# A change to a kernel

A Trainium2 kernel in raw Bass. Each change is traced through the code before it is run; then its result is given, and at the end why.

## The inputs

From the reference program:

~~~python
D_MODEL = 1024
BATCH = 1
SEQ = 256
DEPTH = 2
EPS = 1e-6
PLE_DIM = 256
N_BRANCHES = 4
CONV_CH = 512
CONV_K = 31
SSM_HEADS = 8
SSM_HEAD_DIM = 64
SSM_INNER = SSM_HEADS * SSM_HEAD_DIM
SSM_GROUPS = 2
SSM_STATE = 64
SSM_CONV = 5
SSM_CONV_CH = SSM_INNER + 2 * SSM_GROUPS * SSM_STATE
SSM_CHUNK = 128
ATT_PATTERNS = ((128, 1), (512, 4), (2048, 16))
ATT_GROUPS = len(ATT_PATTERNS)
ATT_HEADS = 8
ATT_HEAD_DIM = 64
ATT_WIDTH = ATT_HEADS * ATT_HEAD_DIM
REL_BUCKETS = 32
REL_MAX_DIST = 1024
FNET_GROUPS = 4
FNET_GROUP_DIM = 128
FNET_WIDTH = FNET_GROUPS * FNET_GROUP_DIM
FFN_DIM = 2816
N_EXPERTS = 8
TOP_K = 2
EXPERT_DIM = 3584
ATT_IN_COLS = 3 * ATT_GROUPS * ATT_WIDTH
CONV_IN_COLS = 2 * CONV_CH
SSM_IN_COLS = SSM_INNER + SSM_CONV_CH + 2 * SSM_HEADS
FNET_IN_COLS = FNET_WIDTH
OFF_CONV = ATT_IN_COLS
OFF_SSM = OFF_CONV + CONV_IN_COLS
OFF_FNET = OFF_SSM + SSM_IN_COLS
IN_COLS = OFF_FNET + FNET_IN_COLS
kernel_name = 'hybrid_parallel_mixer_encoder'
~~~

The reference program's inputs, by name, type and shape:

~~~text
x: float32 [1, 256, 1024]
p: float32 [2, 1, 256, 256]
rel_bias: float32 [32, 24]
norm_mix: float32 [2, 1024]
w_in: float32 [2, 1024, 7440]
conv_dw: float32 [2, 31, 512]
conv_dw_b: float32 [2, 512]
conv_ln_g: float32 [2, 512]
conv_ln_b: float32 [2, 512]
conv_out: float32 [2, 512, 1024]
ssm_conv_w: float32 [2, 5, 768]
ssm_conv_b: float32 [2, 768]
ssm_a_log: float32 [2, 2, 8]
ssm_dt_bias: float32 [2, 2, 8]
ssm_d: float32 [2, 8]
ssm_norm: float32 [2, 512]
ssm_out: float32 [2, 512, 1024]
attn_out: float32 [2, 512, 1024]
fnet_out: float32 [2, 512, 1024]
w_gate: float32 [2, 4, 1024, 1024]
b_gate: float32 [2, 4, 1024]
w_out: float32 [2, 1024, 1024]
norm_ffn: float32 [2, 1024]
ffn_w1: float32 [1, 1024, 2816]
ffn_w3: float32 [1, 1024, 2816]
ffn_w2: float32 [1, 2816, 1024]
moe_router: float32 [1, 1024, 8]
moe_w1: float32 [1, 8, 1024, 3584]
moe_w3: float32 [1, 8, 1024, 3584]
moe_w2: float32 [1, 8, 3584, 1024]
ple_gate: float32 [2, 1024, 1024]
ple_proj: float32 [2, 256, 1024]
final_norm: float32 [1024]
~~~

## The kernel

This version passes the check below. Parts that the changes do not touch are left out, as marked.

~~~python
from contextlib import ExitStack
import math
import numpy as np
import concourse.bass as bass
from concourse import mybir
F32 = mybir.dt.float32
F32R = mybir.dt.float32r
I32 = mybir.dt.int32
U32 = mybir.dt.uint32
ACT = mybir.ActivationFunctionType
ALU = mybir.AluOpType
AX_X = mybir.AxisListType.X
P = 128
D_MODEL = 1024
SEQ = 256
# ... lines 16 to 18 left out
N_BRANCHES = 4
CONV_CH, CONV_K = 512, 31
SSM_HEADS, SSM_HEAD_DIM, SSM_GROUPS, SSM_STATE, SSM_CONV = 8, 64, 2, 64, 5
SSM_INNER = SSM_HEADS * SSM_HEAD_DIM
SSM_CONV_CH = SSM_INNER + 2 * SSM_GROUPS * SSM_STATE
ATT_PATTERNS = ((128, 1), (512, 4), (2048, 16))
ATT_GROUPS, ATT_HEADS, ATT_HEAD_DIM = 3, 8, 64
ATT_WIDTH = ATT_HEADS * ATT_HEAD_DIM
# ... lines 27 to 30 left out
OFF_CONV = 3 * ATT_GROUPS * ATT_WIDTH
OFF_SSM = OFF_CONV + 2 * CONV_CH
# ... lines 33 to 36 left out
TT = SEQ // P
CT = CONV_CH // P
XT = SSM_CONV_CH // P
# ... lines 40 to 43 left out
BLK = 2048
RING = 6
COLS = BLK // KT
# ... lines 47 to 49 left out
MIX_ROUNDS = 10
# ... lines 51 to 53 left out
PASS_ROUNDS = 3 * EXP_CHUNKS // RING
# ... lines 55 to 59 left out
UNIT = BLK // 2
SLOTS = 6
DENSE_UNITS, PASS_UNITS = 6 * DENSE_CHUNKS, 6 * EXP_CHUNKS
DENSE_BLOCKS = 3 * DENSE_CHUNKS
# ... lines 64 to 79 left out
_CONSTS = (("ident", P), ("upto", P), ("from", P), ("before", P), ("ones", P), ("slots", P),
# ... lines 81 to 87 left out
FNET, CONV, SSM, ATT = range(4)
BRANCH_OF = (3, 1, 2, 0)
N_PROJ = 59
# ... lines 91 to 94 left out
T_XBC, T_Z, T_DT, T_FN, T_V = 8, 14, 18, 19, 23
T_Q = T_V + 12
HB = N_BRANCHES // 2
LATE_BLOCKS = HB * BRANCH_BLOCKS + 4
EARLY_BLOCKS = 17
# ... lines 100 to 106 stand in the diff
AK = SEQ + 2 * P
BK = TT * SEQ + 2 * P
DUALS = HP * TT
HEAD_ROWS = ATT_GROUPS * 2 * SEQ
def trunk_program(nc, x, wm, wd, we, wp, pk_in, cst_in, onehot, relb, out):
    ctx = ExitStack()
    with ctx:
        def sb(name, shape, dt=F32):
            return ctx.enter_context(nc.sbuf_tensor(name, shape, dt))
        def sem(name):
            return ctx.enter_context(nc.semaphore(name))
        scratch = nc.dram_tensor("bias_rows", [ATT_HEADS, ATT_GROUPS, 2 * SEQ], F32)
        with nc.sbuf_tensor("ring", [P, RING, BLK], F32) as ring:
# ... lines 120 to 131 stand in the diff
        gt = sb("gt", [P, 2, SEQ])
        with nc.sbuf_tensor("gate_high_c", [P, UNIT], F32R) as ghc:
            pass
        xbcp = sb("xbcp", [P, XT, SEQ + 2 * SPAD])
        with nc.sbuf_tensor("gate_high_b", [P, UNIT], F32R) as ghb:
            pass
# ... lines 138 to 145 left out
        def msb(name, shape, dt=F32):
            return mixers.enter_context(nc.sbuf_tensor(name, shape, dt))
# ... lines 148 to 151 left out
        v = msb("v", [P, TT, ATT_GROUPS * ATT_WIDTH])
        ex = msb("ex", [P, 2, 6, P])
        mm_ = msb("mm", [P, 2, 6, P])
        sc = msb("sc", [P, SSM_GROUPS, 6, P])
# ... lines 156 to 164 left out
        ast = msb("ast", [P, 2, 4])
        with nc.sbuf_tensor("mix_high", [P, KT, SEQ], F32R) as mhi:
            pass
        bias0 = msb("bias0", [P, 2, BK])
        xbc = msb("xbc", [P, XT, SEQ])
        ybr = msb("ybr", [P, N_BRANCHES * CT, SEQ])
        def view(buf, lo, shape, pattern, **sizes):
            n = int(np.prod(shape))
            flat = buf if len(buf.shape) == 2 else buf.rearrange("p a b -> p (a b)") if len(buf.shape) == 3 \
                else buf.rearrange("p a b c -> p (a b c)")
            return flat[:, lo:lo + n] if pattern == "p c -> p c" else flat[:, lo:lo + n].rearrange(pattern, **sizes)
        cv = view(cvfa[:, :], 0, [CT, SEQ], "p (c t) -> p c t", c=CT)
        fa = view(cvfa[:, :], CT * SEQ, [2, TT, 2 * P], "p (a t c) -> p a t c", a=2, t=TT)
        cvx = view(glu_a[:, :, :, :], 0, [CT, SEQ], "p (c t) -> p c t", c=CT)
        ys = view(glu_s[:, :, :, :], 0, [TT, SSM_INNER], "p (t c) -> p t c", t=TT)
        ysq = view(dg[:, :, :], 0, [SSM_INNER], "p c -> p c")
        csr = ysq[0:SSM_HEADS, :]
        fu = ybr[:, 0:CT, :]
        z = view(ybr[:, :, :], 2 * CT * SEQ, [TT, SSM_INNER], "p (t c) -> p t c", t=TT)
        xs = view(ybr[:, :, :], 3 * CT * SEQ, [TT, SSM_INNER], "p (t c) -> p t c", t=TT)
# ... lines 185 to 191 stand in the diff
        wlo = sb("wlo", [P, SLOTS, UNIT], F32R)
        mlo = sb("mix_low", [P, KT, SEQ], F32R)
        hhi = sb("hhi", [P, 2, 2, SEQ], F32R)
# ... lines 195 to 209 left out
        ybr_flat = ybr[:, :, :].rearrange("p c t -> p (c t)")
# ... lines 211 to 213 left out
        ps = ctx.enter_context(nc.psum_tensor("ps", [P, 8 * 512], F32))
        def bank(b, lo=0, n=512):
            return ps[:, 512 * b + lo:512 * b + lo + n]
        def par(name, i=0, n=1):
            return pk[:, AT[name] + i:AT[name] + i + n]
        def con(name, i=0, n=P):
            return cst[:, CAT[name] + i:CAT[name] + i + n]
# ... lines 221 to 237 left out
        s_pj = sem("proj_tile_ready")
        s_pf = sem("proj_tile_copied")
# ... lines 240 to 270 left out
        s_ybs = sem("ssm_branch_ready")
# ... lines 272 to 275 left out
        s_am = sem("neg_max_ready")
        s_e = sem("probs_ready")
        s_t = sem("probs_transposed")
# ... lines 279 to 287 stand in the diff
        s_bm = sem("mix_tile_ready")
        s_wo = sem("w_out_tile_ready")
        s_th = sem("late_unit_hi")
# ... lines 291 to 349 left out
        def mixer_used(l, j):
            if j < PROJ_BLOCKS:
                return s_pj, l * N_PROJ + (2 * j + 2 + (1 if j >= 9 else 0))
            if j < MIX_BLOCKS - LATE_BLOCKS:
                b, k = divmod(j - PROJ_BLOCKS, BRANCH_BLOCKS)
# ... lines 355 to 357 left out
            return s_wl, 2 * block + (2 - 2 * RING)
        def ple_used(l, j):
            return (s_pp, l + 1) if j == PLE_BLOCKS - 1 else (s_ul, l * PLE_UNITS + 2 * j + 2)
# ... lines 361 to 367 stand in the diff
            return 2 * j + 2 + (1 if j >= 9 else 0)
        def tile_w(j, half):
            return [ring[:, j % RING, k * COLS + half * P:k * COLS + half * P + P] for k in range(KT)]
        block = ctx.enter_context(nc.Block())
        @block.sync
        def _(sp):
# ... lines 374 to 382 left out
            for l in range(DEPTH):
# ... lines 384 to 391 left out
                def first_used(j):
                    at = MIX_ROUNDS * RING - RING + j
                    return mixer_used(l, at) if at < MIX_BLOCKS else None
# ... lines 395 to 405 left out
                else:
# ... lines 407 to 415 left out
                    def finish(n):
                        at = DENSE_BLOCKS + n * PASS_ROUNDS * RING
                        for j in range(FIRST_BLOCKS, RING):
                            skip_block(sp, j, split_used(at + j))
                        load_ple(1, lambda j: split_used(at + RING + j) if j < FIRST_BLOCKS else None)
# ... lines 421 to 433 left out
        def _(pe):
            def chain(dst, lhs, rhs):
                for k, (a, b) in enumerate(zip(lhs, rhs)):
                    m = pe.matmul(dst, a, b, start=k == 0, stop=k == len(lhs) - 1)
                return m
            def norm_sum(k, j):
                pe.wait_ge(s_sq, k * KT + (j + 1))
                m = pe.matmul(bank(7, 0, SEQ), con("ones"), mix[:, j, :], start=j == 0, stop=j == KT - 1,
                              skip_group_check=True)
                if j == KT - 1:
                    m.then_inc(s_ms, 1)
            def project(l):
                base = l * N_PROJ
                def room(t):
                    if t >= 4:
                        pe.wait_ge(s_pf, base + (t - 3))
                def weights(j, k, lo, n):
                    at = (k % 4) * COLS + lo
                    return (whi[:, (2 * j + k // 4) % SLOTS, at:at + n],
                            ring_lo[:, j % RING, k * COLS + lo:k * COLS + lo + n])
                def first_block():
                    for k in range(KT):
                        if k % 4 == 0:
                            pe.wait_ge(s_ed, l * (2 * EARLY_BLOCKS) + (k // 4 + 1))
                        if k % 2 == 0:
                            pe.wait_ge(s_eil, l * 4 + (k // 2 + 1))
                        for half in range(2):
                            m = three(bank(half, 0, SEQ), weights(0, k, half * P, P), (xhi[:, k, :], xlo[:, k, :]),
                                      k == 0, k == KT - 1)
                            if k == KT - 1:
                                m.then_inc(s_pj, 1)
                def product(dst, j, operands, first):
                    for k in range(KT):
                        if first and k % 4 == 0:
                            pe.wait_ge(s_ed, l * (2 * EARLY_BLOCKS) + (2 * j + k // 4 + 1))
                        m = three(dst, *operands(k), k == 0, k == KT - 1)
                    m.then_inc(s_pj, 1)
# ... lines 471 to 496 left out
                m.then_inc(s_pj, 1)
# ... lines 498 to 513 left out
            def query_key(l, t):
# ... lines 515 to 519 left out
                else:
                    pe.wait_ge(s_pf, l * N_PROJ + (T_Q + t - 3))
                for k in range(KT):
                    if k % 4 == 0 and t % 2 == 0:
                        pe.wait_ge(s_ql, l * (2 * QK_BLOCKS) + (t + k // 4 + 1))
                    at = k * COLS + t % 2 * P
# ... lines 526 to 529 left out
                m.then_inc(s_pj, 1)
            def fnet(l):
                cumsum_rows(l)
                pe.wait_ge(s_pf, l * N_PROJ + T_Q)
# ... lines 534 to 543 left out
            def fnet_tokens(l, g):
# ... lines 545 to 549 left out
                chain(bank(6 if g % 2 == 0 else 3, 0, SEQ), lhs, rhs).then_inc(s_f2, 1)
            def conv_norm(l, second):
# ... lines 552 to 555 left out
                chain(bank(3, 0, SEQ), [con("ones")] * CT, [cv[:, t, :] for t in range(CT)]).then_inc(s_lns, 1)
# ... lines 557 to 586 left out
            def cumsums(l, hh):
                for g in range(SSM_GROUPS):
                    for part in range(4):
                        d, tt = divmod(part, TT)
                        at = hh + d * SSM_HEADS + g * 4
                        m = pe.matmul(bank(g, part * P, P), dta[:, tt, at:at + 1].to_broadcast([P, P]),
                                      con("from" if d else "upto"), start=True, stop=True)
                    m.then_inc(s_r, 1)
            def head_y(l, hh):
                for g in range(SSM_GROUPS):
                    pe.wait_ge(s_mm, l * SSM_HEADS + (2 * hh + g + 1))
                    for tt, parts in enumerate((((0, 0), (5, 1)), ((4, 0), (1, 1)))):
                        lo = hh * 64 + g * 256
                        m = chain(bank(2, g * P + tt * 64, 64), [mm_[:, g, b, :] for b, _ in parts],
                                  [xs[:, s, lo:lo + 64] for _, s in parts])
                    m.then_inc(s_y, 1)
            def query_key_heads(l):
                cumsums(l, 0)
                for hh in range(SSM_HEADS // SSM_GROUPS):
                    for t in range(5):
                        query_key(l, 5 * hh + t)
                        if hh >= 2 and t == 2:
                            conv_norm(l, hh - 2)
                    head_y(l, hh)
                    if hh < SSM_HEADS // SSM_GROUPS - 1:
                        cumsums(l, hh + 1)
                for t in range(20, 24):
                    query_key(l, t)
            def ssm_out(l):
                pe.wait_ge(s_pf, l * N_PROJ + (T_Q + 22))
                scores(l, 0)
                pe.wait_ge(s_yc, l * SSM_YC + SSM_YC)
                for c in range(CT):
                    for tt in range(TT):
                        m = pe.transpose(bank(c // 2, (c % 2) * SEQ + tt * P, P), ys[:, tt, c * P:c * P + P],
                                         con("ident"))
                m.then_inc(s_yt, 1)
            def branch_tile(l, b, m_):
# ... lines 625 to 630 left out
                col = (m_ % 4) * P
                chain(bank(6 + m_ % 2, 0, SEQ),
                      [ring[:, out_j % RING, c * 512 + col:c * 512 + col + P] for c in range(CT)],
                      [ybr[:, b * CT + c, :] for c in range(CT)])
                for k in range(KT):
                    if k % 4 == 0 and m_ % 2 == 0:
                        pe.wait_ge(s_gl, l * (2 * HB * 4) + (b * KT + m_ + k // 4 + 1))
                    at = k * COLS + m_ % 2 * P
                    hi = k % 4 * COLS + m_ % 2 * P
                    m = three(bank(6 + m_ % 2, SEQ, SEQ),
                              (gate_slot(m_ // 2, k // 4)[:, hi:hi + P], ring_lo[:, j % RING, at:at + P]),
                              (xhi[:, k, :], xlo[:, k, :]), k == 0, k == KT - 1)
                m.then_inc(s_br, 1)
            def scores(l, d):
                i, tt = divmod(d, TT)
                if d:
                    pe.wait_ge(s_sb, l * UNITS + 2 * d)
                for g in range(ATT_GROUPS):
                    at, n = (0, SEQ) if g == 0 else (SEQ + (g - 1) * P, P)
                    key = 0 if g == 0 else (1 - tt) * P
                    for u in range(2):
                        m = pe.matmul(bank(4 + u, at, n),
                                      qk[64 * u:64 * u + 64, g, i, tt * P:tt * P + P],
                                      qk[64 * u:64 * u + 64, ATT_GROUPS + g, i, key:key + n], start=True, stop=True)
                m.then_inc(s_s, 1)
# ... lines 656 to 680 stand in the diff
                    transposes(l, d)
                    if d < DUALS - 1:
# ... lines 683 to 695 stand in the diff
                return pe.matmul(dst, lhs[1], rhs[0], start=False, stop=last, skip_group_check=True)
            def both(hi, lo, *at):
                return hi[at], lo[at]
            def branches(l):
                for b in range(HB, N_BRANCHES):
                    units = l * LATE_UNITS + (b - HB) * BRANCH_UNITS
                    def gate(m_):
                        pe.wait_ge(s_bm, l * (N_BRANCHES * KT) + b * KT + (m_ - 1))
                        first = m_ // 4 * 6 + (m_ % 4 // 2) * 4
                        for u in range(2):
                            pe.wait_ge(s_tl, units + (first + u + 1))
                            for k in range(4 * u, 4 * u + 4):
                                col = (k % 4) * COLS + (m_ % 2) * P
                                three(bank(4 + m_ % 4, SEQ, SEQ),
                                      both(whi, wlo, slice(None), (first + u) % SLOTS, slice(col, col + P)),
                                      both(xhi, xlo, slice(None), k), k == 0, k == KT - 1)
                    def out_part(m_):
                        for c in range(CT):
                            at = m_ // 4 * 6 + 2 + c // 2
                            pe.wait_ge(s_tl, units + (at + 1))
                            col = (c % 2) * 512 + (m_ % 4) * P
                            m = three(bank(4 + m_ % 4, 0, SEQ), both(whi, wlo, slice(None), at % SLOTS, slice(col, col + P)),
                                      both(hhi, hlo, slice(None), c // 2, c % 2), c == 0, c == CT - 1)
                        m.then_inc(s_br, 1)
# ... lines 720 to 727 stand in the diff
            def mix_out(l):
                units = l * LATE_UNITS + HB * BRANCH_UNITS
                def part(m_, first, last):
                    for k in range(first, last):
# ... lines 732 to 736 left out
                        col = (k % 4) * COLS + (m_ % 2) * P
                        m = three(bank(m_ % 4, 0, SEQ), both(whi, wlo, slice(None), OUT_SLOT[unit], slice(col, col + P)),
# ... lines 739 to 757 left out
            def dense():
                def up(c, slot, units):
                    if c is not None:
                        pe.wait_ge(s_hm, c)
                    for u in range(4):
                        pe.wait_ge(s_wl, units + (u + 1))
                        for k in (2 * u, 2 * u + 1):
                            if slot == 0 and c is None and k % 2 == 0:
                                pe.wait_ge(s_xl, u + 1)
                            for t in range(4):
                                col = (k % 2) * 512 + t * P
                                m = three(bank(t, 0, SEQ), both(whi, wlo, slice(None), (slot + u) % SLOTS,
                                                                slice(col, col + P)),
                                          both(xhi, xlo, slice(None), k), k == 0, k == KT - 1)
                        m.then_inc(s_wu, 1)
                def down(c, slot, units, par_, first=False, last=False):
                    pe.wait_ge(s_hl, c + 1)
                    for half in range(2):
                        pe.wait_ge(s_wl, units + (half + 1))
                        for m_ in range(KT):
                            m = three(bank(4 + m_ // 2, (m_ % 2) * SEQ, SEQ),
                                      both(whi, wlo, slice(None), (slot + half) % SLOTS, slice(m_ * P, m_ * P + P)),
# ... lines 780 to 793 left out
            def route():
                pe.wait_ge(s_xn, 4 * KT)
                for tt in range(TT):
                    m = chain(bank(4, tt * N_EXPERTS, N_EXPERTS), [xn[:, k, tt * P:tt * P + P] for k in range(KT)],
# ... lines 798 to 810 left out
            def experts(passes):
# ... lines 812 to 819 left out
                def up_unit(cc, u, slot, units):
                    pe.wait_ge(s_wl, units + (u + 1))
                    for k in (2 * u, 2 * u + 1):
                        col = (k % 2) * 512
# ... lines 824 to 895 left out
            def ple(l, passes):
# ... lines 897 to 906 left out
                for m_ in range(KT):
                    if m_ >= 3:
                        pe.wait_ge(s_pg, l * KT + (m_ - 2))
                    for k in range(KT):
# ... lines 911 to 915 left out
                        col = (k % 4) * COLS + (m_ % 2) * P
# ... lines 917 to 946 left out
        def _(act):
# ... lines 948 to 954 left out
            def early_high(l, j):
                if j < EARLY_BLOCKS:
                    if j >= 3:
                        act.wait_ge(s_pj, l * N_PROJ + proj_tiles(j - 3))
                    elif l:
                        act.wait_ge(s_pl, (l - 1) * KT + (2, KT, 6)[j])
                    act.wait_ge(s_loaded[j % RING], (l * LAYER0_ROUNDS + (j // RING + 1)) * 16)
                    for u in range(2):
                        act.activation(whi[:, (2 * j + u) % SLOTS, :], ring[:, j % RING, u * UNIT:u * UNIT + UNIT],
                                       ACT.Copy).then_inc(s_eh, 1)
            def project(l):
                base = l * N_PROJ
                def tile(t, dst, func=ACT.Copy, rows=(0, SEQ)):
                    act.wait_ge(s_pj, base + (t + 1))
                    act.activation(dst, bank(t % 4, *rows), func).then_inc(s_pf, 1)
                def early_highs(j):
                    early_high(l, j)
                def input_highs(first, last):
                    for k in range(first, last):
                        act.wait_ge(s_xn, l * (2 * KT) + (2 * k + 2))
                        act.activation(xhi[:, 2 * k:2 * k + 2, :], xn[:, 2 * k:2 * k + 2, :],
                                       ACT.Copy).then_inc(s_eih, 1)
# ... lines 977 to 986 left out
                for pair in range(2):
                    for c in range(2):
                        tile(4 * pair + c, glu_a[:, pair, c, :])
                    if l == 0 and pair == 1:
                        act.wait_ge(s_relT, 1)
                        act.activation(rows_sb, ps[0:ATT_HEADS, 4 * 512:7 * 512].rearrange("p (g c) -> p g c", g=3),
                                       ACT.Copy).then_inc(s_relC, 1)
# ... lines 994 to 1008 left out
                tile(T_DT, dts[:, 0, :], rows=(0, TT * DT))
# ... lines 1010 to 1013 left out
                for j in range(6):
# ... lines 1015 to 1020 left out
                    if j >= 4:
                        query_key_highs(l, EARLY_BLOCKS + j - 4)
# ... lines 1023 to 1030 stand in the diff
                for u in range(2):
                    act.activation(qk_slot(j, u), ring[:, j % RING, u * UNIT:u * UNIT + UNIT], ACT.Copy).then_inc(s_qh, 1)
            def gate_highs(l, n):
                if n >= 4 * HB:
# ... lines 1035 to 1042 left out
                for u in range(2):
                    act.activation(gate_slot(n, u), ring[:, j % RING, u * UNIT:u * UNIT + UNIT], ACT.Copy).then_inc(s_gh, 1)
# ... lines 1045 to 1048 left out
            def cumsum_rows(l):
                act.wait_ge(s_cr, l + 1)
                act.activation(csr, ps[0:SSM_HEADS, 7 * 512:8 * 512], ACT.Copy).then_inc(s_crc, 1)
            def fnet(l):
                cumsum_rows(l)
                for g in range(FNET_GROUPS):
# ... lines 1055 to 1057 left out
                    act.activation(fa[:, g % 2, :, :], bank(4 + g % 2).rearrange("p (t c) -> p t c", t=TT),
                                   ACT.Copy).then_inc(s_f1c, 1)
# ... lines 1060 to 1062 left out
            def fnet_tokens(l, g):
                act.wait_ge(s_f2, l * FNET_GROUPS + (g + 1))
                act.activation(ybr[:, FNET * CT + g, :], bank(6 if g % 2 == 0 else 3, 0, SEQ),
                               ACT.Copy).then_inc(s_f2c, 1)
            def ssm(l):
                for c in range(XT):
                    act.wait_ge(s_xc, l * (XT * SSM_CONV) + (c + 1) * SSM_CONV)
                    act.activation(xbc[:, c, :], xbc[:, c, :], ACT.Silu).then_inc(s_xa, 1)
# ... lines 1071 to 1073 left out
            def conv_silu(l):
                act.wait_ge(s_lnc, l * 5 + 5)
                for c in range(CT):
                    act.activation(ybr[:, CONV * CT + c, :], cvx[:, c, :], ACT.Silu, bias=par("ln_b", c),
                                   scale=par("ln_g", c)).then_inc(s_lna, 1)
            def query_key(l, t):
                act.wait_ge(s_pj, l * N_PROJ + (T_Q + t + 1))
                src, dst = bank(4 + t % 4, 0, SEQ), qk[:, t // HP, t % HP, :]
                if t // HP < ATT_GROUPS:
                    src = src[:, ::-1]
                if t // HP != ATT_GROUPS:
                    src = src.rearrange("p (i a) -> p a i", a=TT)
# ... lines 1086 to 1092 stand in the diff
                for part in range(4):
                    act.activation(ex[:, g, part, :], ex[:, g, part, :], ACT.Exp,
                                   bias=csn[:, part, hh + g * 4:hh + g * 4 + 1])
                act.activation(ex[:, g, 4, :], bank(g, P, P), ACT.Exp, bias=nb[:, g, 0:1])
                act.activation(ex[:, g, 5, :], bank(g, 2 * P, P), ACT.Exp, bias=nb[:, g, 1:2]).then_inc(s_ex, 1)
            def query_key_heads(l):
# ... lines 1099 to 1104 stand in the diff
                    decay(l, hh, 1)
                    for t in range(1, 4):
                        query_key(l, 5 * hh + t)
                    if hh == 3:
                        conv_root(l)
                    query_key(l, 5 * hh + 4)
# ... lines 1111 to 1116 left out
                    query_key(l, t)
                act.wait_ge(s_yt, l + 1)
                for c in range(CT):
# ... lines 1120 to 1125 stand in the diff
                act.wait_ge(s_br, n + (m_ + 1))
                act.wait_ge(s_bm, n + (m_ + 1))
                act.activation(gs[:, m_ % 2, :], bank(first_bank + m_ % banks, SEQ, SEQ), ACT.Tanh,
                               bias=half_b[:, bass.ds(b * KT + m_, 1)], scale=0.5).then_inc(s_sg, 1)
            def probs(l, d):
                for u in range(2):
                    act.wait_ge(s_am, l * UNITS + (2 * d + u + 1))
                    act.activation(sa[:, u, :], sa[:, u, :], ACT.Exp, bias=ast[:, u, 0:1],
                                   accum_out=ast[:, u, 1:2]).then_inc(s_e, 1)
            def copy_transposed(l, d):
                for u in range(2):
# ... lines 1137 to 1146 stand in the diff
                        late_first(l, 2)
                    gate(l, d // 4, 2 * d % KT + 1)
# ... lines 1149 to 1160 stand in the diff
                act.activation(whi[:, u % SLOTS if slot is None else slot, :], ring[:, j % RING, lo:lo + UNIT], ACT.Copy).then_inc(s_th, 1)
            def mix_high(l, k):
                act.wait_ge(s_bm, l * (N_BRANCHES * KT) + ((N_BRANCHES - 1) * KT + 2 * k + 4))
                act.activation(mhi[:, 2 * k:2 * k + 2, :], mix[:, 2 * k:2 * k + 2, :], ACT.Copy).then_inc(s_ih, 1)
            def late_first(l, first):
                act.wait_ge(s_s, (l + 1) * DUALS)
                for u in range(first, first + 2):
                    late_high(u, l * LAYER0_ROUNDS + HB, PROJ_BLOCKS + u // 2)
            def branches(l):
                free_after = (2, 2, 4, 4, 4, 4, 6, 6, 8, 8, 8, 8)
                for b in range(HB, N_BRANCHES):
                    done = l * (N_BRANCHES * KT) + b * KT
                    def highs_of(first, n):
                        for u in range(first, first + n):
# ... lines 1175 to 1187 stand in the diff
                        gate(l, b, m_, 4, 4)
                        gate(l, b, m_ + 1, 4, 4)
                        if m_ < 6:
# ... lines 1191 to 1210 left out
            def high(units, first, u, r, j):
                slot = (first + u) % SLOTS
                act.wait_ge(s_loaded[j % RING], (r + (j // RING + 1)) * 16)
                act.wait_ge(s_wu, units + (u + 1))
                lo = (first + u) % 2 * UNIT
                act.activation(whi[:, slot, :], ring[:, j % RING, lo:lo + UNIT], ACT.Copy).then_inc(s_wh, 1)
# ... lines 1217 to 1219 left out
            def dense():
                for k in range(4):
                    act.wait_ge(s_xn, KT + 2 * k + 2)
                    act.activation(xhi[:, 2 * k:2 * k + 2, :], xn[:, 2 * k:2 * k + 2, :], ACT.Copy).then_inc(s_xh, 1)
                highs(2, 2, 6, MIX_ROUNDS, 1)
                def chunk(c, par_, n, units, r, j, first=False):
# ... lines 1226 to 1228 left out
                    act.activation(hs[:, :, :], ps[:, 0:1024].rearrange("p (b t) -> p b t", b=2)[:, :, 0:SEQ],
# ... lines 1230 to 1233 left out
                    act.activation(hhi[:, par_, :, :], hid[:, :, :], ACT.Copy).then_inc(s_hh, 1)
# ... lines 1235 to 1243 left out
            def route():
                act.wait_ge(s_rc, RC_EXP)
                act.activation(rt[:, :, 1:2], rt[:, :, 0:1], ACT.Exp).then_inc(s_re, 1)
                for j in range(4):
                    act.wait_ge(s_xq, j + 1)
                    tt, half = j // 2, j % 2
                    act.activation(mix[:, tt * 4 + half * 2:tt * 4 + half * 2 + 2, :],
                                   bank(2 * tt + half).rearrange("p (c t) -> p c t", c=2), ACT.Copy).then_inc(s_xqc, 1)
            def experts():
                act.wait_ge(s_rr, 1)
                n_p = act.value_load(passes_sb[0:1, 0:1], min_val=N_EXPERTS, max_val=MAX_PASSES)
                def tokens(n):
                    for j in range(2):
                        act.wait_ge(s_xg, n * 2 + (j + 1))
                        act.activation(xhi[:, 4 * j:4 * j + 4, 0:P], bank(6 + j).rearrange("p (c t) -> p c t", c=4),
                                       ACT.Copy).then_inc(s_xgc, 1)
                def sums(n):
                    act.wait_ge(s_wu, n * PASS_UNITS + (DENSE_UNITS + FIRST_UNITS + SLOTS))
                    act.activation(yx[:, :], ps[:, 4 * 512:6 * 512], ACT.Copy).then_inc(s_edc, 1)
# ... lines 1263 to 1267 left out
                with act.Fori(0, n_p) as q:
# ... lines 1269 to 1271 left out
                    def chunk(k, cc, j, rr):
# ... lines 1273 to 1276 left out
                        if cc == EXP_CHUNKS - 2:
                            act.wait_ge(s_st, q + 1)
                            act.activation(sca[:, :], bank(6, 0, SEQ), ACT.Copy).then_inc(s_stc, 1)
                        act.wait_ge(s_ht, c0 + k + (1 - DENSE_CHUNKS))
                        act.activation(hhi[:, cc % 2, :, 0:P], bank(2 + cc % 2, 0, SEQ).rearrange(
                            "p (h t) -> p h t", h=2), ACT.Copy).then_inc(s_hh, 1)
# ... lines 1283 to 1297 left out
            def ple(l, n_p=None):
# ... lines 1299 to 1301 left out
                def unit(u):
# ... lines 1303 to 1310 left out
                    act.activation(whi[:, PLE_SLOT[l][u], :], ring[:, j, u % 2 * UNIT:u % 2 * UNIT + UNIT],
                                   ACT.Copy).then_inc(s_uh, 1)
                for u in range(4):
                    unit(u)
                for k in range(4):
                    act.wait_ge(s_h, l * KT + (2 * k + 2))
                    act.activation(xhi[:, 2 * k:2 * k + 2, :], h[:, 2 * k:2 * k + 2, :], ACT.Copy).then_inc(s_phh, 1)
# ... lines 1318 to 1354 left out
        def _(dve):
# ... lines 1356 to 1368 left out
            def early_low(l, j):
                for u in range(2):
                    dve.wait_ge(s_eh, l * (2 * EARLY_BLOCKS) + (2 * j + u + 1))
# ... lines 1372 to 1374 left out
            def glu_pair(l, pair):
                dve.wait_ge(s_pf, l * N_PROJ + (4 * pair + 4))
# ... lines 1377 to 1400 left out
            def conv(l, first, last):
                n = l * (CT * CONV_K)
                for op in range(first, last):
# ... lines 1404 to 1407 left out
                    col = par("conv_dw", op)
# ... lines 1409 to 1415 left out
            def ssm_conv(l, first, last):
                n = l * (XT * SSM_CONV)
                for c in range(first, last):
                    dve.wait_ge(s_pf, l * N_PROJ + (T_XBC + c + 1))
                    for tap in range(SSM_CONV):
                        col = par("ssm_w", tap * XT + c)
# ... lines 1422 to 1428 left out
            def time_steps(l):
                dve.wait_ge(s_pf, l * N_PROJ + (T_DT + 1))
# ... lines 1431 to 1492 left out
            def ssm_scores(l):
                for g in range(SSM_GROUPS):
                    dve.wait_ge(s_bc, l * 2 + (g + 1))
                    src = bank(6 + g)
                    dve.tensor_tensor(sc[:, g, 0, :], src[:, 0:P], con("upto"), ALU.mult)
                    dve.tensor_tensor(sc[:, g, 1, :], src[:, 3 * P:4 * P], con("upto"), ALU.mult)
                    dve.tensor_tensor(sc[:, g, 2, :], src[:, 0:P], con("from"), ALU.mult)
                    dve.tensor_tensor(sc[:, g, 3, :], src[:, 3 * P:4 * P], con("from"), ALU.mult)
                    dve.tensor_copy(sc[:, g, 4, :], src[:, P:2 * P])
                    dve.tensor_copy(sc[:, g, 5, :], src[:, 2 * P:3 * P]).then_inc(s_sc, 1)
            def query_key_lows(l, n):
                for i in range(n):
                    u = qk_made[0]
                    if u == 2 * QK_BLOCKS:
                        return
                    qk_made[0] = u + 1
                    j, at = EARLY_BLOCKS + u // 2, u % 2 * UNIT
                    dve.wait_ge(s_qh, l * (2 * QK_BLOCKS) + (u + 1))
                    dve.tensor_tensor(ring_lo[:, j % RING, at:at + UNIT], ring[:, j % RING, at:at + UNIT],
                                      qk_slot(j, u % 2), ALU.subtract).then_inc(s_ql, 1)
            def gate_lows(l, n):
                if n >= 4 * HB:
                    return
                j = PROJ_BLOCKS + n // 4 * BRANCH_BLOCKS + GATE_BLOCK[n % 4]
                for u in range(2):
                    dve.wait_ge(s_gh, l * (8 * HB) + (2 * n + u + 1))
                    at = u * UNIT
                    dve.tensor_tensor(ring_lo[:, j % RING, at:at + UNIT], ring[:, j % RING, at:at + UNIT],
                                      gate_slot(n, u), ALU.subtract).then_inc(s_gl, 1)
            def ssm_heads(l):
# ... lines 1523 to 1525 left out
                for hh in range(SSM_HEADS // SSM_GROUPS):
                    n = l * SSM_HEADS + hh * 2
                    for g in range(SSM_GROUPS):
                        dve.wait_ge(s_r, n + (g + 1))
                        head = hh + g * 4
                        dve.tensor_tensor(nb[:, g, 0:1], bank(g, P - 1, 1), csn[:, 0, head:head + 1],
                                          ALU.add).then_inc(s_hc, 1)
                        dve.tensor_tensor(nb[:, g, 1:2], bank(g, 3 * P, 1), csn[:, 3, head:head + 1],
                                          ALU.add).then_inc(s_hc, 1)
# ... lines 1535 to 1544 stand in the diff
                    if hh < 2:
                        conv(l, CONV_LATE + 12 * hh + 6, CONV_LATE + 12 * hh + 12)
                    elif hh == 2:
# ... lines 1548 to 1554 stand in the diff
                dve.wait_ge(s_ex, n + (g + 1))
                for blocks, tt, d in ((slice(0, 5, 4), 0, 0), (slice(1, 2), 1, 0), (slice(2, 3), 0, 1),
                                      (slice(3, 6, 2), 1, 1)):
                    i = dve.scalar_tensor_tensor(out=mm_[:, g, blocks, :], in0=ex[:, g, blocks, :],
                                                 scalar=dt_[:, tt, hh + d * SSM_HEADS + g * 4:hh + d * SSM_HEADS + g * 4 + 1],
                                                 in1=sc[:, g, blocks, :], op0=ALU.mult, op1=ALU.mult)
                i.then_inc(s_md, 1)
                dve.wait_ge(s_md, n + (g + 1))
                dve.tensor_tensor(mm_[:, g, 0:2, :], mm_[:, g, 0:2, :], mm_[:, g, 2:4, :], ALU.add).then_inc(s_mm, 1)
            def head_y(l, hh, n, g):
                dve.wait_ge(s_y, n + 2)
                lo, head = hh * 64 + g * 256, hh + g * 4
# ... lines 1567 to 1571 left out
            def ssm_out(l):
                c0 = l * SSM_YC
                query_key_lows(l, 4)
# ... lines 1575 to 1585 left out
                dve.reciprocal(yst[:, 6:8], yst[:, 4:6]).then_inc(s_yc, 1)
                dve.wait_ge(s_yc, c0 + 5)
                for tt in range(TT):
# ... lines 1589 to 1594 stand in the diff
                dve.wait_ge(s_sg, n + (m_ + 1))
                if b == 0:
                    dve.scalar_tensor_tensor(out=mix[:, m_, :], in0=gs[:, m_ % 2, :], scalar=1.0,
# ... lines 1598 to 1605 left out
            def biased(l, d, u):
                i, tt = divmod(d, TT)
                n = l * UNITS + 2 * d + u
                dve.wait_ge(s_s, l * DUALS + (d + 1))
                if tt == 0:
                    dve.wait_ge(s_bia[i % 2], (l * HP // 2 + (i // 2 + 1)) * 64)
                if d:
                    dve.wait_ge(s_t, n - 1)
                rows = bias[i % 2][:, u, :].rearrange("p (b k) -> p b k", b=3)
                dve.scalar_tensor_tensor(out=sa[:, u, :].rearrange("p (b k) -> p b k", b=2),
                                         in0=bank(4 + u).rearrange("p (b k) -> p b k", b=2),
                                         scalar=float(ATT_HEAD_DIM) ** -0.5,
                                         in1=rows[:, 1:3, :] if tt else rows[:, 0:3:2, :],
                                         op0=ALU.mult, op1=ALU.add).then_inc(s_sb, 1)
                dve.wait_ge(s_sb, n + 1)
# ... lines 1621 to 1649 stand in the diff
                            late_low(l * LATE_UNITS, u, PROJ_BLOCKS)
            def late_low(units, u, j, slot=None):
                slot = u % SLOTS if slot is None else slot
                dve.wait_ge(s_th, units + (u + 1))
                lo = u % 2 * UNIT
                dve.tensor_tensor(wlo[:, slot, :], ring[:, j % RING, lo:lo + UNIT], whi[:, slot, :],
# ... lines 1656 to 1660 left out
            def branches(l):
                for b in range(HB, N_BRANCHES):
                    units = l * LATE_UNITS + (b - HB) * BRANCH_UNITS
# ... lines 1664 to 1666 left out
                    dve.wait_ge(s_lbh, l * HB + b + (1 - HB))
                    dve.tensor_tensor(hlo[:, :, :, :].rearrange("p a b t -> p (a b) t"),
                                      ybr[:, b * CT:b * CT + CT, :],
# ... lines 1670 to 1679 left out
                for u in range(2, 6):
                    late_low(l * LATE_UNITS + HB * BRANCH_UNITS, u, PROJ_BLOCKS + u // 2)
            def mix_out(l):
                for m_ in range(KT):
                    if m_ == 4:
                        for u in range(6, 8):
                            late_low(l * LATE_UNITS + HB * BRANCH_UNITS, u, PROJ_BLOCKS + u // 2, OUT_SLOT[u])
# ... lines 1687 to 1691 left out
            def low(units, first, u, r, j):
                slot = (first + u) % SLOTS
                dve.wait_ge(s_wh, units + (u + 1))
                lo = (first + u) % 2 * UNIT
                dve.tensor_tensor(wlo[:, slot, :], ring[:, j % RING, lo:lo + UNIT], whi[:, slot, :],
# ... lines 1697 to 1915 left out
        def _(pool):
# ... lines 1917 to 1925 left out
            def load_bias(i):
                for u in range(2):
                    at = (2 * i + u) * HEAD_ROWS
# ... lines 1929 to 1935 left out
            for l in range(DEPTH):
# ... lines 1937 to 1945 left out
                for i in range(2, HP):
                    pool.wait_ge(s_sb, l * UNITS + 4 * (i - 1))
# ... lines 1948 to 1966 left out
def _mixer_blocks(w_in, w_gate, branch_out, w_out):
    c = OFF_CONV
    conv = [_cols(w_in, c + o, c + o + COLS) for o in (0, CONV_CH, COLS, CONV_CH + COLS)]
    xbc = OFF_SSM + SSM_INNER
# ... lines 1971 to 1991 left out
             "before": t[:, None] < t[None], "ones": np.ones((P, P)), "slots": np.tile(t, (P, 1)),
# ... lines 1993 to 2057 left out
~~~

## The check

Each version is built for the chip and then run in the instruction-level simulator with its race detector on. The run must end, and the outputs must be finite and agree with the reference within bounds. A version can fail by a data race, a semaphore race, a deadlock, NaN or inf, wrong values, a read of memory that it has not written, or a refusal by the build. The simulator fills memory that was never written with NaN and refuses most reads of bytes that still belong to an earlier tile. The race detector takes semaphore waits and drains, with what follows from them, as order. Queue order serves between TensorE's matmuls and transposes, except in the row-tile case below; on another engine it does not order a compute instruction's write after an earlier compute instruction's read, whatever the distance. It also counts as data races, when nothing orders them, two engines on one PSUM bank and 32-partition quadrant, reads included; two matmuls from different row tiles of one tiling mode into one bank and quadrant; and two Pool instructions in which different Q7 cores both read or both write the same 16 partitions, the cores being counted from each operand's start partition. A wait on an engine's compute instruction covers its earlier compute instructions. Most reads of SBUF or PSUM bytes last written under another tensor's name are refused, padding included.

## Change 1, to the kernel above

~~~diff
--- before.py
+++ after.py
@@ -100,7 +100,8 @@
 BRANCH_UNITS, LATE_UNITS = 2 * BRANCH_BLOCKS, 2 * LATE_BLOCKS
 UNITS = ATT_HEADS * TT
 CONV_LATE = CT * CONV_K - 24
-QK_SLOTS = 4
+QK_SLOTS = 6
+QK_AHEAD = QK_SLOTS // 2
 QK_BLOCKS = PROJ_BLOCKS - EARLY_BLOCKS
 GATE_BLOCK = (0, 2, 3, 5)
 HP = ATT_HEADS // 2
@@ -120,12 +121,14 @@
             pass
         ring_lo = sb("ring_lo", [P, RING, BLK], F32R)
         h = sb("h", [P, KT, SEQ])
+        with nc.sbuf_tensor("query_key_high_x", [P, 2, UNIT], F32R) as qhx:
+            pass
         xn = sb("xn", [P, KT, SEQ])
         xhi = sb("xhi", [P, KT, SEQ], F32R)
         xlo = sb("xlo", [P, KT, SEQ], F32R)
         pk = sb("params_sb", [P, PK])
         cst = sb("constants_sb", [P, CK])
-        with nc.sbuf_tensor("query_key_high", [P, QK_SLOTS, UNIT], F32R) as qhi:
+        with nc.sbuf_tensor("query_key_high", [P, 4, UNIT], F32R) as qhi:
             pass
         mix = sb("mix", [P, KT, SEQ])
         gs = sb("gs", [P, 2, SEQ])
@@ -185,7 +188,6 @@
         bias = [bias0, view(cvfa[:, :], 0, [2, BK], "p (u k) -> p u k", u=2)]
         sa = view(ex[:, :, :, :], 0, [2, AK], "p (u k) -> p u k", u=2)
         pt = view(mm_[:, :, :, :], 0, [2, AK], "p (u k) -> p u k", u=2)
-        ao = view(xbc[:, :, :], 0, [TT, ATT_WIDTH], "p (t c) -> p t c", t=TT)
         mixers.close()
         gha = sb("gate_high_a", [P, 2, UNIT], F32R)
         whi = sb("whi", [P, SLOTS, UNIT], F32R)
@@ -279,9 +281,8 @@
         s_tc = sem("probs_transposed_copied")
         s_o = sem("attn_out_ready")
         s_dn = sem("denominator_inverted")
+        s_pn = sem("probs_normalized")
         s_oc = sem("attn_out_scaled")
-        s_ot = sem("attn_out_transposed")
-        s_yba = sem("attn_branch_ready")
         s_br = sem("branch_tile_ready")
         s_sg = sem("gate_ready")
         s_bt = sem("gated_tile")
@@ -361,7 +362,8 @@
         def ple_round(l):
             return LAYER0_ROUNDS + MIX_ROUNDS + 1 if l else MIX_ROUNDS + DENSE_ROUNDS
         def qk_slot(j, u):
-            return qhi[:, (2 * (j - EARLY_BLOCKS) + u) % QK_SLOTS, :]
+            slot = (2 * (j - EARLY_BLOCKS) + u) % QK_SLOTS
+            return qhx[:, slot - 4, :] if slot >= 4 else qhi[:, slot, :]
         def gate_slot(n, u):
             return (ghb[:, :] if u else gha[:, 0, :]) if n % 2 == 0 else (ghc[:, :] if u else gha[:, 1, :])
         def proj_tiles(j):
@@ -656,25 +658,28 @@
             def transposes(l, d):
                 for u in range(2):
                     n = l * UNITS + 2 * d + u
-                    pe.wait_ge(s_e, n + 1)
+                    pe.wait_ge(s_pn, n + 1)
                     if d:
                         pe.wait_ge(s_tc, n - 1)
+                    else:
+                        pe.wait_ge(s_ybs, l + 1)
                     for b in range(AK // P):
                         m = pe.transpose(bank(u, b * P, P), sa[:, u, b * P:b * P + P], con("ident"))
                     m.then_inc(s_t, 1)
             def values(l, d):
                 i, tt = divmod(d, TT)
-                for u in range(2):
-                    n = l * UNITS + 2 * d + u
-                    pe.wait_ge(s_tc, n + 1)
-                    if d:
-                        pe.wait_ge(s_oc, n - 1)
-                    col = (2 * i + u) * ATT_HEAD_DIM
-                    chain(bank(2 + u, 0, ATT_HEAD_DIM), [pt[:, u, b * P:b * P + P] for b in range(4)],
-                          [v[:, key, g * ATT_WIDTH + col:g * ATT_WIDTH + col + ATT_HEAD_DIM]
-                           for key, g in ((0, 0), (1, 0), (1 - tt, 1), (1 - tt, 2))]).then_inc(s_o, 1)
+                pe.wait_ge(s_tc, l * UNITS + 2 * d + 2)
+                if d >= 2:
+                    pe.wait_ge(s_oc, l * DUALS + (d - 1))
+                for b, (key, g) in enumerate(((0, 0), (1, 0), (1 - tt, 1), (1 - tt, 2))):
+                    for u in range(2):
+                        col = g * ATT_WIDTH + (2 * i + u) * ATT_HEAD_DIM
+                        at = (2 + d % 2) * 512
+                        m = pe.matmul(ps[64 * u:64 * u + 64, at:at + P], v[:, key, col:col + ATT_HEAD_DIM],
+                                      pt[:, u, b * P:b * P + P], start=b == 0, stop=b == 3, skip_group_check=True)
+                m.then_inc(s_o, 1)
             def attention(l):
-                pe.wait_ge(s_ybs, l + 1)
+                pe.wait_ge(s_pf, l * N_PROJ + N_PROJ)
                 pe.wait_ge(s_lna, l * (CT + 1) + (CT + 1))
                 for d in range(DUALS):
                     branch_tile(l, d // 4, 2 * d % KT)
@@ -683,13 +688,6 @@
                         scores(l, d + 1)
                     branch_tile(l, d // 4, 2 * d % KT + 1)
                     values(l, d)
-            def attention_out(l):
-                pe.wait_ge(s_oc, l * UNITS + UNITS)
-                for c in range(CT):
-                    for tt in range(TT):
-                        m = pe.transpose(bank(c // 2, (c % 2) * SEQ + tt * P, P), ao[:, tt, c * P:c * P + P],
-                                         con("ident"))
-                m.then_inc(s_ot, 1)
             def three(dst, lhs, rhs, first, last):
                 pe.matmul(dst, lhs[0], rhs[0], start=first, stop=False, skip_group_check=True)
                 pe.matmul(dst, lhs[0], rhs[1], start=False, stop=False, skip_group_check=True)
@@ -720,8 +718,6 @@
                     for m_ in range(0, KT, 2):
                         gate(m_)
                         gate(m_ + 1)
-                        if b == HB and m_ == 0:
-                            attention_out(l)
                         pe.wait_ge(s_lbl, l * HB + b + (1 - HB))
                         out_part(m_)
                         out_part(m_ + 1)
@@ -1023,8 +1019,10 @@
             def query_key_highs(l, j):
                 if j >= PROJ_BLOCKS:
                     return
-                if j >= EARLY_BLOCKS + 2:
-                    act.wait_ge(s_pj, l * N_PROJ + (T_Q + 2 * (j - EARLY_BLOCKS) - 2))
+                if j >= EARLY_BLOCKS + QK_AHEAD:
+                    act.wait_ge(s_pj, l * N_PROJ + (T_Q + 2 * (j - EARLY_BLOCKS - QK_AHEAD) + 2))
+                elif j == EARLY_BLOCKS + QK_AHEAD - 1:
+                    act.wait_ge(s_pj, l * N_PROJ + T_DT + 1)
                 else:
                     act.wait_ge(s_xc, (l + 1) * (XT * SSM_CONV))
                 act.wait_ge(s_loaded[j % RING], (l * LAYER0_ROUNDS + (j // RING + 1)) * 16)
@@ -1086,7 +1084,7 @@
                     dst = dst.rearrange("p (a i) -> p a i", a=TT)
                 act.activation(dst, src, ACT.Copy).then_inc(s_pf, 1)
                 if t % 2:
-                    query_key_highs(l, EARLY_BLOCKS + t // 2 + 2)
+                    query_key_highs(l, EARLY_BLOCKS + t // 2 + QK_AHEAD)
             def decay(l, hh, g):
                 n = l * SSM_HEADS + 2 * hh + g
                 act.wait_ge(s_hc, n * SSM_HC + SSM_HC)
@@ -1099,6 +1097,7 @@
                 for tt in range(TT):
                     act.wait_ge(s_xt, l * TT + (tt + 1))
                     act.activation(xs[:, tt, :], bank(4 + tt), ACT.Copy).then_inc(s_xtc, 1)
+                query_key_highs(l, EARLY_BLOCKS + QK_AHEAD - 1)
                 for hh in range(SSM_HEADS // SSM_GROUPS):
                     decay(l, hh, 0)
                     query_key(l, 5 * hh)
@@ -1120,6 +1119,7 @@
                     m = act.activation(ybr[:, SSM * CT + c, :], bank(c // 2, (c % 2) * SEQ, SEQ), ACT.Copy,
                                        scale=par("ssm_norm", c))
                 m.then_inc(s_ybs, 1)
+                probs(l, 0)
                 gate_highs(l, 1)
             def gate(l, b, m_, first_bank=6, banks=2):
                 n = l * (N_BRANCHES * KT) + b * KT
@@ -1137,10 +1137,11 @@
                     act.wait_ge(s_t, l * UNITS + (2 * d + u + 1))
                     act.activation(pt[:, u, :], bank(u), ACT.Copy).then_inc(s_tc, 1)
             def attention(l):
-                probs(l, 0)
                 for d in range(DUALS):
                     gate(l, d // 4, 2 * d % KT)
                     copy_transposed(l, d)
+                    if d:
+                        attention_out(l, d - 1)
                     if d < DUALS - 1:
                         probs(l, d + 1)
                     else:
@@ -1149,12 +1150,12 @@
                     gate_highs(l, d + 2)
                     if d == DUALS - 2:
                         late_first(l, 0)
-            def attention_out(l):
-                act.wait_ge(s_ot, l + 1)
-                for j in range(2):
-                    m = act.activation(ybr[:, ATT * CT + 2 * j:ATT * CT + 2 * j + 2, ::-1].rearrange(
-                        "p c (i a) -> p c a i", a=TT), bank(j).rearrange("p (c a i) -> p c a i", c=2, a=TT), ACT.Copy)
-                m.then_inc(s_yba, 1)
+                attention_out(l, DUALS - 1)
+            def attention_out(l, d):
+                i, tt = divmod(d, TT)
+                act.wait_ge(s_o, l * DUALS + (d + 1))
+                act.activation(ybr[:, ATT * CT + i, ::-1].rearrange("p (i a) -> p a i", a=TT)[:, tt, :],
+                               bank(2 + d % 2, 0, P), ACT.Copy).then_inc(s_oc, 1)
             def late_high(u, r, j, slot=None):
                 act.wait_ge(s_loaded[j % RING], (r + (j // RING + 1)) * 16)
                 lo = u % 2 * UNIT
@@ -1175,13 +1176,12 @@
                             act.wait_ge(s_br, done + (free_after[u - SLOTS] if u >= SLOTS else free_after[u + SLOTS] - KT))
                             late_high(u, l * LAYER0_ROUNDS + b, PROJ_BLOCKS + u // 2)
                     act.wait_ge(s_br, done)
-                    if b > HB:
-                        act.wait_ge(s_yba, l + 1)
+                    if b == BRANCH_OF.index(0):
+                        act.wait_ge(s_oc, l * DUALS + DUALS)
                     act.activation(hhi[:, :, :, :].rearrange("p a b t -> p (a b) t"),
                                    ybr[:, b * CT:b * CT + CT, :], ACT.Copy).then_inc(s_lbh, 1)
                     if b == HB:
                         highs_of(4, 2)
-                        attention_out(l)
                     else:
                         highs_of(2, 4)
                     for m_ in range(0, KT, 2):
@@ -1535,10 +1535,9 @@
                         dve.tensor_tensor(ex[:, g, 0:4, :], bank(g).rearrange("p (b t) -> p b t", b=4),
                                           csp[:, :, head:head + 1].to_broadcast([P, 4, P]),
                                           ALU.min).then_inc(s_hc, 1)
-                    head_mix(l, hh, n, 0)
-                    query_key_lows(l, 1)
-                    head_mix(l, hh, n, 1)
-                    query_key_lows(l, 1)
+                    for g in range(SSM_GROUPS):
+                        head_mix(l, hh, n, g)
+                        query_key_lows(l, 1)
                     if hh < 2:
                         conv(l, CONV_LATE + 12 * hh, CONV_LATE + 12 * hh + 6)
                     query_key_lows(l, 1)
@@ -1548,7 +1547,7 @@
                         conv_center(l)
                     else:
                         conv_scale(l)
-                    query_key_lows(l, 3 if hh % 2 else 1)
+                    query_key_lows(l, 2)
                     for g in range(SSM_GROUPS):
                         head_y(l, hh, n, g)
             def head_mix(l, hh, n, g):
@@ -1589,6 +1588,9 @@
                     i = dve.tensor_scalar(ys[:, tt, :], ys[:, tt, :], yst[:, 6 + tt:7 + tt], None, ALU.mult)
                 i.then_inc(s_yc, 1)
                 gate_lows(l, 0)
+                for u in range(2):
+                    biased(l, 0, u)
+                normalized(l, 0)
                 gate_lows(l, 1)
             def gated(l, b, m_, first_bank=6, banks=2):
                 n = l * (N_BRANCHES * KT) + b * KT
@@ -1621,29 +1623,21 @@
                 dve.tensor_reduce(ast[:, u, 2:3], sa[:, u, :], AX_X, ALU.max).then_inc(s_mx, 1)
                 dve.wait_ge(s_mx, n + 1)
                 dve.tensor_scalar(ast[:, u, 0:1], ast[:, u, 2:3], -1.0, None, ALU.mult).then_inc(s_am, 1)
-            def inverse(l, d):
+            def normalized(l, d):
                 dve.wait_ge(s_e, l * UNITS + (2 * d + 2))
-                dve.wait_ge(s_oc, l * UNITS + 2 * d)
                 dve.reciprocal(ast[:, :, 3:4], ast[:, :, 1:2]).then_inc(s_dn, 1)
-            def scaled(l, d):
-                i, tt = divmod(d, TT)
                 dve.wait_ge(s_dn, l * DUALS + (d + 1))
                 for u in range(2):
-                    dve.wait_ge(s_o, l * UNITS + (2 * d + u + 1))
-                    col = (2 * i + u) * ATT_HEAD_DIM
-                    dve.tensor_scalar(ao[:, tt, col:col + ATT_HEAD_DIM], bank(2 + u, 0, ATT_HEAD_DIM),
-                                      ast[:, u, 3:4], None, ALU.mult).then_inc(s_oc, 1)
+                    dve.tensor_scalar(sa[:, u, :], sa[:, u, :], ast[:, u, 3:4], None, ALU.mult).then_inc(s_pn, 1)
             def attention(l):
-                for u in range(2):
-                    biased(l, 0, u)
                 for d in range(DUALS):
                     gated(l, d // 4, 2 * d % KT)
-                    inverse(l, d)
                     if d < DUALS - 1:
                         for u in range(2):
                             biased(l, d + 1, u)
                     gated(l, d // 4, 2 * d % KT + 1)
-                    scaled(l, d)
+                    if d < DUALS - 1:
+                        normalized(l, d + 1)
                     gate_lows(l, d + 2)
                     if d == DUALS - 2:
                         for u in range(2):
~~~

### Trace

1. Hunks in order.
 - Constants: `QK_SLOTS` 4 to 6, and `QK_AHEAD` = 3.
 - SBUF: `qhx`, 8 KiB, opened and closed just before `xn`. `qhi` stays at 4 slots. The `ao` view of `xbc` goes.
 - Semaphores: `s_pn` added, `s_ot` and `s_yba` removed, `s_oc` now counts once per dual.
 - `qk_slot`: slots 4 and 5 map to `qhx`.
 - PE: `transposes` waits `s_pn`, and `s_ybs` at d=0. `values` writes banks 2 and 3 in two partition halves. `attention` waits `s_pf`. `attention_out` is gone.
 - ACT: high-part waits change, `probs(l, 0)` moves earlier, and `attention_out(l, d)` writes the ATT part of `ybr`. Branch 3 waits `s_oc`.
 - DVE: the low-part cadence changes, `biased(l, 0, u)` moves earlier, and `normalized` replaces `inverse` and `scaled`.

2. Does `qhx` hit live `xn` bytes? Its 2·1024·4 = 8192 bytes equal `xn`'s 8·256·4. Block 19 (EARLY_BLOCKS+2) uses slots 4 and 5 and waits `s_pj >= l*N_PROJ + T_DT + 1`, tile 18 done. PE took `s_eil` before that, so the high and low copies of `xn` are past. Printed `xn` readers such as `route` come after a new norm. PE and DVE read `qhx` only after ACT writes it under that name.

3. Slot reuse: t=1 makes block 20, slots 0 and 1, waiting T_Q+2, so tiles 0 and 1 have been read. t=17 makes block 28, slots 4 and 5, waiting T_Q+18, so block 25 is finished. The load of block 19 over block 13 needs `s_pj` = 29, which also frees `ring_lo` slot 1. Closed.

4. Can the low cadence hang? Lows per head go from 4,6,4,6 to 5,5,5,5, both 20. With L made beforehand (lines 1523 to 1525 are left out), tile 4 needs 6 lows and tile 14 needs 16 before `head_y`. The new totals L+5 and L+15 are each one above the old L+4 and L+14. With L=4 the highest low before `head_y` at hh=0 is u=8, block 4, made after tile 3, which precedes `head_y(0)`. At hh=3 it is u=23, block 11, after tile 17. No cycle.

5. Values layout: `pt` is [key, query] and `v` is [key, 64], so the output is [64, 128] at partitions 0 and 64. K is 128 for both, so they share one row tile. The halves lie in quadrants 0-1 and 2-3; the Trainium skill's PSUM page makes zero regions per bank and quadrant, so interleaved `start` flags do not clear each other. Old column (2i+u)·64+h becomes chunk i, partition 64u+h. The destination `::-1` with `(i a) -> a i` at `tt` matches the old copy. Values agree.

6. Banks: `values(d)` uses bank 2+d%2 and waits `s_oc >= d-1` from d=2. For d=2 that is one copy, bank 2 emptied; for d=7 it is six, bank 3 last read by copy 5. Banks 0 and 1 at d=0 wait `s_ybs`. Banks 6 and 7 wait `s_pf` = N_PROJ. Closed.

7. `sa` and `ast`: DVE writes `sa[u]` for d+1 after `s_t >= 2d+u+1`, and PE took `s_pn` before those transposes. So the old normalising reads of `ast[...,3]` are also past. The reciprocal waits `s_e`, and the scaling waits `s_dn`. At d=7, `s_pn` reaches 16, which `transposes(7)` needs. The ACT and DVE loops meet without a cycle: `attention_out(d-1)` needs only `values(d-1)`, from the previous trip.

8. `ybr`: the ATT part also holds `xs`. Its PE reads are earlier in the queue, and the DVE output work ended before `s_yc`, which PE took. Branch 3 copies after `s_oc` = 8, and branch 2 is ordered by `s_ybs` through PE. Closed.

9. Waits lost with `scaled`: at d=7 the old DVE ran `dve.wait_ge(s_o, ...)` for both units, so the last `values` had finished before DVE left `attention`. The new DVE never waits on `s_o`. Its last step is `gated(15)`, waiting `s_sg`, behind `s_br` of tile 15. PE issues `branch_tile(15)` before `values(7)`, so that wait does not cover `values(7)`.

10. What does DVE write next? ACT runs `late_first(l, 2)` at d=7, before gate 15, so `s_th` reaches 4 without `values(7)`. Then `branches(l)` on DVE has lines 1664 to 1666 before its `s_lbh` wait. These are left out, but units 2 and up of `wlo` are not made in `attention`, where only `range(2)` is. The old chain through `s_o` ordered such a write after the last `v` and `pt` reads.

11. Does `wlo` overlap `v`? After `mixers.close()` come `gha` at 0-8 KiB, `whi` at 8-32 and `wlo` at 32-56, with slots 2 to 4 at 40-52. `v` is 12 KiB and is filled while `whi` serves the early blocks, so it starts at 32 KiB or later. Slots 0 and 1 are written at d=6, before `values(7)`, so `v` cannot lie at 32-40. An 8 KiB `cvfa` there fits: `bias[1]` is last read by `biased(7)`, just ahead of that `late_low`. `v` would then start at 40 KiB, under slots 2 to 4. The exact list (lines 148 to 151) is left out, so this is an inference.

12. The trip at risk: PE `values(7)` waits `s_tc` = 16 and reads `v[:, key, col:col+64]` for heads 6 and 7. DVE, released by `s_th` = 3 or 4, may write `wlo` slots 2 and 3. The ACT wait on `s_o` in `attention_out(l, 7)` reaches DVE only through `s_lbh`, after those lines. No printed wait joins the two.

13. Weighing: slots, banks, layout and counts close. The open item is the lost `s_o` order on DVE before late low parts land over `v`. It would be reported as a data race on SBUF, ahead of any value mismatch; the doubt is in the unprinted layout and lines 1664 to 1666. If it passes, that is the riskiest access, closed only by `s_lbh`.

Verdict before the run: it fails with a data race (chance of passing: 34 in 100).

### Result

The version passed the check.

## Why change 1 passed

A near version failed with a data race:

~~~text
PsumBankConflict: PSUM bank conflict (core 0): PE WRITE(ps) and the earlier Activation READ(ps) both use PSUM bank 6, partitions 0-31, and nothing orders them: the earlier instruction is Activation instruction #207 and engine PE is only synchronized with Activation instructions through #206.
Prior Instruction I-9877 : ACT Activation wait:S[proj_tile_ready]>=58 out=[dt.float32@qk_set+5632:[[6144, 128], [1, 256]]] in=[dt.float32@ps_set+3072:[[4096, 128], [1, 2], [2, 128]], 0, 1, 0] func=ActivationFunctionType.Copy  update:S[proj_tile_copied]++1
[cut]
~~~

From that version to this one:

~~~diff
--- before.py
+++ after.py
@@ -680,4 +680,5 @@
                 m.then_inc(s_o, 1)
             def attention(l):
+                pe.wait_ge(s_pf, l * N_PROJ + N_PROJ)
                 pe.wait_ge(s_lna, l * (CT + 1) + (CT + 1))
                 for d in range(DUALS):
~~~

The easiest place to break is PE's entry into attention. The diff moves `pe.wait_ge(s_ybs, l + 1)` into `transposes` at d=0, after `branch_tile(l, 0, 0)` has written `bank(6 + m_ % 2, 0, SEQ)`, which is bank 6. ACT's last query/key copies read `bank(4 + t % 4, 0, SEQ)`: t=22 uses bank 6, t=23 bank 7.

The near version lacks only the added wait. Its message names an ACT copy waiting for `proj_tile_ready` 58, with input at `ps_set+3072`. That is T_Q+22+1 = 58 and 6·512 = 3072, so t=22. PE's write is likely the first `branch_tile`, as the message does not print that instruction. The earlier wait in `ssm_out`, T_Q+22 = 57, covers copies only through t=21.

`pe.wait_ge(s_pf, l * N_PROJ + N_PROJ)` requires all 59 copies, covering t=22 and t=23, before either bank is written. Before the change, the `s_ybs` wait did this: ACT increments `s_ybs` after its last `query_key` copy.

The deciding rule is that two engines on one PSUM bank and quadrant must be ordered. The check and the message state it, and the Trainium skill's PSUM page describes the same collision on the chip.

The trace in hindsight. Step 9 is right: DVE no longer waits on `s_o`, and the wait on tile 15 does not cover `values(7)`. The forecast went wrong in what steps 10 to 13 built on it. Step 11's "`v` would then start at 40 KiB" was a guess at an address. The printed lines bound `v` only from below. `late_first` waits `s_s >= (l + 1) * DUALS`, which shows that late high parts were held behind the score reads; it does not place `v` under `wlo` slots 2 and 3. Step 10 likewise assumed that low units 2 and up are made before the `s_lbh` wait, which no printed line shows. After `s_lbh` they would be safe: ACT increments it after `attention_out(l, DUALS - 1)`, which waits for the last `s_o`. A race needed both assumptions, so the forecast should have stayed with what was printed. The pass shows that no such unordered overlap was found, but not which assumption fails.

Step 6 gave the real risk half a line, "Banks 6 and 7 wait `s_pf` = N_PROJ", without noting that the moved `s_ybs` wait used to cover those copies.

To carry over. When a wait moves later in an engine's queue, list every PSUM bank read or written between its old and new place, and check that each is still ordered after the other engines' last accesses to it, reads included. For two engines' compute instructions on SBUF, a lost wait is a data race only if an overlap of the two buffers is shown as well; in PSUM a shared bank and quadrant is enough.
